# A change to a kernel

A Trainium2 kernel in Tile for eight cores. Each change is traced through the code before it is run; then its result is given, and at the end why.

## The inputs

From the reference program:

~~~python
D_MODEL = 1024
BATCH = 1
SEQ = 2048
DEPTH = 1
N_META = 16
ATT_HEAD_DIM = 128
ATT_HEADS = D_MODEL // ATT_HEAD_DIM
ATT_WIDTH = ATT_HEADS * ATT_HEAD_DIM
LRU_WIDTH = D_MODEL
LRU_BLOCK_DIM = 64
LRU_BLOCKS = LRU_WIDTH // LRU_BLOCK_DIM
MIX_WIDTH = ATT_WIDTH + LRU_WIDTH
IN_WIDTH = 4 * ATT_WIDTH + 2 * LRU_WIDTH
CONV_WIDTH = 4
LRU_C = 8.0
Q_BLOCK = 128
RMS_EPS = 1e-6
kernel_name = "hymba_stickbreak_rglru_hybrid"
_drawn_inputs = setup_float32
def setup_float32(seed: int = 0) -> dict:
    key = jax.random.key(0)
    ks = jax.random.split(key, 16)
    f32 = jnp.float32
    x = jax.random.normal(ks[0], (BATCH, SEQ, D_MODEL), f32)
    meta_tokens = jax.random.normal(ks[1], (N_META, D_MODEL), f32)
    pre_g = 1.0 + 0.02 * jax.random.normal(ks[2], (DEPTH, D_MODEL), f32)
    post_g = 1.0 + 0.02 * jax.random.normal(ks[3], (DEPTH, D_MODEL), f32)
    w_in = jax.random.normal(ks[4], (DEPTH, D_MODEL, IN_WIDTH), f32) * D_MODEL ** -0.5
    w_out = jax.random.normal(ks[5], (DEPTH, MIX_WIDTH, D_MODEL), f32) * MIX_WIDTH ** -0.5
    att_out_g = 1.0 + 0.02 * jax.random.normal(ks[6], (DEPTH, ATT_WIDTH), f32)
    lru_out_g = 1.0 + 0.02 * jax.random.normal(ks[7], (DEPTH, LRU_WIDTH), f32)
    conv_w = jax.random.normal(ks[8], (DEPTH, CONV_WIDTH, LRU_WIDTH), f32) * CONV_WIDTH ** -0.5
    conv_b = 0.1 * jax.random.normal(ks[9], (DEPTH, LRU_WIDTH), f32)
    gate_a_w = jax.random.normal(ks[10], (DEPTH, LRU_BLOCKS, LRU_BLOCK_DIM, LRU_BLOCK_DIM), f32) * LRU_BLOCK_DIM ** -0.5
    gate_a_b = 0.1 * jax.random.normal(ks[11], (DEPTH, LRU_WIDTH), f32)
    gate_x_w = jax.random.normal(ks[12], (DEPTH, LRU_BLOCKS, LRU_BLOCK_DIM, LRU_BLOCK_DIM), f32) * LRU_BLOCK_DIM ** -0.5
    gate_x_b = 0.1 * jax.random.normal(ks[13], (DEPTH, LRU_WIDTH), f32)
    a_c = jax.random.uniform(ks[14], (DEPTH, LRU_WIDTH), f32, 0.9, 0.999)
    a0 = a_c ** (1.0 / LRU_C)
    lru_lambda = jnp.log(a0) - jnp.log1p(-a0)
    return {"x": x, "meta_tokens": meta_tokens, "pre_g": pre_g, "post_g": post_g,
            "w_in": w_in, "w_out": w_out, "att_out_g": att_out_g, "lru_out_g": lru_out_g,
            "conv_w": conv_w, "conv_b": conv_b, "gate_a_w": gate_a_w, "gate_a_b": gate_a_b,
            "gate_x_w": gate_x_w, "gate_x_b": gate_x_b, "lru_lambda": lru_lambda}
def setup_float32(seed=0):
    import zlib
    import numpy as np
    out = dict(_drawn_inputs(seed))
    spreads = {}
    factors = {'pre_g': 2.768,
     'post_g': 4.242,
     'att_out_g': 5.473,
     'lru_out_g': 5.939,
     'gate_a_b': 5.026,
     'gate_x_b': 3.06}
    for name, (base, spread) in spreads.items():
        noise = np.random.default_rng([zlib.crc32(name.encode()), seed]).standard_normal(out[name].shape)
        drawn = base * np.exp(spread * noise) if base else spread * noise
        out[name] = __import__('jax').numpy.asarray(drawn.astype(out[name].dtype))
    for name, factor in factors.items():
        out[name] = (out[name] * factor).astype(out[name].dtype)
    return out
def setup_inputs():
    return {k: jnp.asarray(v).astype(jnp.bfloat16) for k, v in setup_float32(0).items()}
~~~

## The kernel

This version passes the check below.

~~~python
import ml_dtypes
import numpy as np
import concourse.bass as bass
from concourse import mybir
F32 = mybir.dt.float32
BF = mybir.dt.bfloat16
A = mybir.ActivationFunctionType
O = mybir.AluOpType
AX = mybir.AxisListType
ALL = ("core_a", "core_b", "hbm")
G = [list(range(8))]
EPS = 1e-6
NWARM = 12
SCALE = float(1.0 / np.sqrt(128.0).astype(np.float32))
def input_shard_spec():
    return {
        "conv_w": (None, None, ALL),
        "conv_b": (None, ALL),
        "gate_a_b": (None, ALL),
        "gate_x_b": (None, ALL),
        "lru_lambda": (None, ALL),
        "att_out_g": (None, ALL),
        "lru_out_g": (None, ALL),
        "gate_a_w": (None, ALL, None, None),
        "gate_x_w": (None, ALL, None, None),
    }
PIECES = ((0, 4), (4, 2), (6, 1), (7, 1))
def shape_of(p):
    T = 32 * PIECES[p][1]
    return T, 128 // T, 8 * T
COL = {1: 0, 2: 512, 3: 768}
def piece_of(i):
    j = i // 2
    p = next(p for p, (a, n) in enumerate(PIECES) if j < a + n)
    return p, 4 * (i % 2), 32 * (j - PIECES[p][0])
def kernel(tc, ins, outs):
    nc = tc.nc
    out = outs[0][0]
    x = ins["x"][0]
    with (
        tc.sbuf_pool(name="const", bufs=1) as cp,
        tc.sbuf_pool(name="work", bufs=2) as wp,
        tc.psum_pool(name="ps", bufs=2) as ps,
    ):
        ident_d = nc.inline_tensor(np.eye(128).astype(ml_dtypes.bfloat16), name="ident_d")
        qi = np.arange(128)
        mask_np = np.where(qi[None, :] < qi[:, None], 0.0, -1e30).astype(ml_dtypes.bfloat16)
        mask_d = nc.inline_tensor(mask_np, name="mask_d")
        same = [qi[None, :] % t == qi[:, None] % t for t in (64, 32)]
        gm_d = nc.inline_tensor(np.concatenate(same, axis=1).astype(np.float32), name="gm_d")
        pid = nc.sync.partition_id()
        xloc = cp.tile([128, 4, 1024], BF, name="xloc", tag="rt")
        ident = cp.tile([128, 128], BF, name="ident")
        for b, n in ((0, 1), (1, 1), (2, 2)):
            nc.scalar.dma_start(
                out=xloc[:, b : b + n], in_=x[128 * b : 128 * (b + n), :].rearrange("(b p) d -> p b d", p=128)
            )
            if b == 0:
                nc.scalar.dma_start(out=ident[:], in_=ident_d[:])
        rows = cp.tile([32, 128], BF, name="rows")
        nc.vector.memset(rows[:], 0.0)
        nc.scalar.dma_start(out=rows[0:8, :], in_=ins["pre_g"][0].rearrange("(a p) -> a p", p=128))
        xres0 = cp.tile([128, 1024], BF, name="xres0")
        xres1 = cp.tile([128, 1024], BF, name="xres1")
        xown = [xres0[:]] + [xres1[:, COL[p] : COL[p] + shape_of(p)[2]] for p in (1, 2, 3)]
        def load_own(p):
            T, G_, N = shape_of(p)
            for j in range(PIECES[p][1]):
                for g in range(G_):
                    k = g * T + 32 * j
                    nc.sync.dma_start(
                        out=xown[p][k : k + 32, :],
                        in_=x[bass.ds(pid * 32 + 256 * (PIECES[p][0] + j), 32), g * N : g * N + N],
                    )
        prow = cp.tile([32, 128], BF, name="prow")
        nc.vector.memset(prow[:], 0.0)
        nc.gpsimd.dma_start(out=prow[8:12, :], in_=ins["conv_w"][0])
        for j, n in enumerate(["conv_b", "gate_a_b", "gate_x_b", "lru_lambda", "att_out_g", "lru_out_g"]):
            nc.gpsimd.dma_start(out=prow[12 + j : 13 + j, :], in_=ins[n][:, :])
        win = cp.tile([128, 8, 6, 128], BF, name="win")
        wv = ins["w_in"][0].rearrange("(a p) c -> p a c", p=128)
        def load_win(g):
            nc.sync.dma_start(out=win[:, :, g, :], in_=wv[:, :, bass.ds(pid * 128 + g * 1024, 128)])
        xg2 = wp.tile([128, 2048], BF, name="xg2", tag="yl")
        xg = xg2[:, 0:1024]
        nc.sync.dma_start(out=xg, in_=x[bass.ds(pid * 128 + 512, 128), :])
        load_win(0)
        load_win(1)
        xsh2 = wp.tile([128, 2048], BF, name="xsh2", tag="yl")
        xsh, xsh_h = xsh2[:, 0:1024], xsh2[:, 1024:1536]
        nc.sync.dma_start(out=xsh, in_=x[bass.ds((pid // 2) * 128 + 1536, 128), :])
        nc.sync.dma_start(out=xsh_h, in_=x[bass.ds((pid // 2) * 128 + 1536, 128), bass.ds((pid % 2) * 512, 512)])
        xm = wp.tile([16, 1024], BF, name="xm", tag="om", bufs=4)
        nc.sync.dma_start(out=xm[:, 0:1024], in_=ins["meta_tokens"][:, :])
        load_win(2)
        load_win(3)
        load_win(4)
        load_win(5)
        mask = cp.tile([128, 128], BF, name="mask")
        nc.sync.dma_start(out=mask[:], in_=mask_d[:])
        gw = {}
        for n in ("gate_a_w", "gate_x_w"):
            t = cp.tile([128, 128], BF, name=n)
            nc.vector.memset(t[:], 0.0)
            nc.sync.dma_start(out=t[0:64, 0:64], in_=ins[n][0, 0])
            nc.sync.dma_start(out=t[64:128, 64:128], in_=ins[n][0, 1])
            gw[n] = t
        for p in range(4):
            load_own(p)
        pg = cp.tile([128, 1024], BF, name="pg")
        nc.sync.dma_start(out=pg[:], in_=ins["post_g"][0:1, :].broadcast_to([128, 1024]))
        mhalf = cp.tile([128, 1], F32, name="mhalf")
        nc.vector.memset(mhalf[:], -0.5)
        eps8 = cp.tile([128, 1], F32, name="eps8")
        nc.vector.memset(eps8[:], EPS / 8)
        epsv = cp.tile([128, 1], F32, name="epsv")
        nc.vector.memset(epsv[:], EPS)
        ones = cp.tile([128, 1], BF, name="ones")
        nc.vector.memset(ones[:], 1.0)
        u03 = cp.tile([128, 2, 4096], BF, name="u03", tag="u03")
        u0 = u03[:, 0].rearrange("p (a b t) -> p a b t", a=8, b=4)
        ag = [
            cp.tile([128, 8, 8, 128], BF, name="ag0", tag="ag0")[:],
            u03[:, 1].rearrange("p (r a t) -> p r a t", r=8, a=4),
        ]
        uTm = cp.tile([128, 8, 128], BF, name="uTm")
        nc.gpsimd.memset(uTm[:], 0.0)
        def rstd(msum, q):
            r = wp.tile([128, 1], F32, name="rs_r", tag="rs_r", bufs=4)
            nc.gpsimd.tensor_tensor(out=r[q, :], in0=msum, in1=mhalf[q, :], op=O.pow)
            return r
        def norm_sq(src, n, on_act=True):
            sq = wp.tile([n, 1024], BF, name="sq", tag="sq")
            ss = wp.tile([n, 1], F32, name="ss", tag="ss", bufs=4)
            if on_act:
                nc.scalar.activation(sq[:], src, A.Square, accum_out=ss[:])
            else:
                nc.vector.scalar_tensor_tensor(
                    out=sq[:], in0=src, scalar=1.0, in1=src, op0=O.mult, op1=O.mult, accum_out=ss[:]
                )
            return ss
        def norm_root(ss, n):
            r = wp.tile([n, 1], F32, name="nr", tag="nr", bufs=4)
            nc.scalar.activation(r[:], ss[:], A.Sqrt, scale=1.0 / 1024.0, bias=epsv[0:n, :])
            return r
        def norm_x(src, r, n, na=8):
            nc.vector.reciprocal(out=r[:], in_=r[:])
            xs = wp.tile([n, 1024], BF, name="xs", tag="xs")
            nc.vector.tensor_scalar(out=xs[:, 0 : na * 128], in0=src, scalar1=r[:, 0:1], scalar2=None, op0=O.mult)
            pt = ps.tile([128, 8, 128], BF, name="pt", tag="wT")
            for a in range(na):
                nc.tensor.transpose(pt[:, a, 0:n], xs[:, a * 128 : (a + 1) * 128], ident[0:n, 0:n])
            return pt
        def norm_out(pt, dst, n, na=8):
            nc.vector.tensor_copy(out=dst, in_=pt[:, 0:na, 0:n])
        def gather(p, un):
            with tc.collective(replica_groups=G, shared_outs=[ag[p]], sems=1, stream=f"ag{p}") as cc:
                inc = cc.remote_dma_broadcast_einops(
                    ag[p].rearrange("p r a t -> p r (a t)"),
                    un[:].rearrange("p a t -> p (a t)"),
                    remote_sem=cc.sems[0],
                    repeat="R p f -> S p R f",
                )
                cc.wait_inc(cc.sems[0], inc, acquire=[ag[p]])
        preg = cp.tile([128, 8], BF, name="preg")
        def scale_win(g, eng):
            eng.tensor_tensor(
                out=win[:, :, g, :],
                in0=win[:, :, g, :],
                in1=preg[:].unsqueeze(2).broadcast_to([128, 8, 128]),
                op=O.mult,
            )
        prm = cp.tile([128, 32], F32, name="prm")
        conv_b, ga_b, gx_b, lam, att_g, lru_g = (prm[:, 12 + j : 13 + j] for j in range(6))
        cdiag = cp.tile([128, 4, 128], BF, name="cdiag")
        c8 = cp.tile([128, 1], F32, name="c8")
        c8n = cp.tile([128, 1], F32, name="c8n")
        sp = cp.tile([128, 1], F32, name="sp")
        def params():
            prm_ps = ps.tile([128, 32], BF, name="prm_ps", tag="mm")
            nc.tensor.transpose(prm_ps[:], prow[:], ident[0:32, 0:32])
            nc.vector.tensor_copy(out=prm[:], in_=prm_ps[:])
            nc.vector.tensor_scalar(out=sp[:], in0=lam, scalar1=-1.0, scalar2=None, op0=O.mult)
            nc.vector.tensor_tensor(out=sp[:], in0=sp[:], in1=lam, op=O.max)
            nc.scalar.activation(sp[:], sp[:], A.Sigmoid)
            nc.scalar.activation(sp[:], sp[:], A.Ln)
            nc.vector.scalar_tensor_tensor(out=sp[:], in0=lam, scalar=0.0, in1=sp[:], op0=O.min, op1=O.add)
            nc.vector.tensor_scalar(out=c8[:], in0=sp[:], scalar1=-8.0, scalar2=None, op0=O.mult)
            nc.vector.tensor_scalar(out=c8n[:], in0=sp[:], scalar1=8.0, scalar2=None, op0=O.mult)
            for j in range(4):
                nc.vector.tensor_scalar(
                    out=cdiag[:, j], in0=ident[:], scalar1=prm[:, 8 + j : 9 + j], scalar2=None, op0=O.mult
                )
        wout = cp.tile([128, 16, 1024], BF, name="wout")
        wo = ins["w_out"][0].rearrange("(a p) c -> p a c", p=128)
        def load_wout():
            for h in range(2):
                nc.vector.tensor_copy(out=wout[:, 8 * h, 0:2], in_=ag[1][:, 7, 3, 126:128])
                nc.sync.dma_start(out=wout[:, h * 8 : (h + 1) * 8], in_=wo[:, h * 8 : (h + 1) * 8])
        NP = 17 * 128
        kT = cp.tile([128, NP], BF, name="kT")
        qT = cp.tile([128, 2048], BF, name="qT")
        v = cp.tile([128, 17, 128], BF, name="v")
        ga = cp.tile([128, 2048], BF, name="ga")
        gl = cp.tile([128, 2048], BF, name="gl")
        xl = cp.tile([128, 4 + 2064], BF, name="xl")
        nc.vector.memset(xl[:, 0:3], 0.0)
        def u(g, a):
            if g == 0:
                return u0[:, a]
            if g == 3:
                return ag[1][:, a // 4 :: 2, a % 4, :]
            return ag[0][:, 4 * (g - 1) : 4 * g, a, :]
        def ub(g, b, a):
            if g == 0:
                return u0[:, a, b]
            if g == 3:
                return ag[1][:, 2 * b + a // 4, a % 4, :]
            return ag[0][:, 4 * (g - 1) + b, a, :]
        def proj(which, g, use):
            p = ps.tile([128, 512], F32, name="mm", tag="mm")
            for a in range(8):
                nc.tensor.matmul(p[:], lhsT=win[:, a, which, :], rhs=u(g, a), start=a == 0, stop=a == 7)
                if a % 2 == 1 and a < 7:
                    yield
            use(p)
            yield
        def proj_meta(which):
            p = ps.tile([128, 16], F32, name="mm", tag="mm")
            for a in range(8):
                nc.tensor.matmul(p[:], lhsT=win[:, a, which, :], rhs=uTm[:, a, 112:128], start=a == 0, stop=a == 7)
            return p
        def proj_q(g):
            cp_ = nc.scalar.copy if g < 3 else nc.vector.tensor_copy
            return proj(0, g, lambda p: cp_(qT[:, g * 512 : (g + 1) * 512], p[:]))
        def proj_k(g):
            cp_ = nc.scalar.copy if g < 3 else nc.vector.tensor_copy
            return proj(1, g, lambda p: cp_(kT[:, 128 + g * 512 : 128 + (g + 1) * 512], p[:]))
        def proj_x(g):
            return proj(4, g, lambda p: nc.scalar.copy(xl[:, 19 + g * 512 : 19 + (g + 1) * 512], p[:]))
        def proj_v(g):
            p = ps.tile([128, 4, 128], F32, name="mm", tag="mm")
            for b in range(4):
                for a in range(8):
                    nc.tensor.matmul(p[:, b], lhsT=ub(g, b, a), rhs=win[:, a, 2, :], start=a == 0, stop=a == 7)
                if b < 3:
                    yield
            nc.vector.tensor_copy(out=v[:, 1 + 4 * g : 5 + 4 * g], in_=p[:])
            yield
        def gate(which, g, dst, gvec):
            def use(p):
                s = wp.tile([128, 512], BF, name="sg", tag="sg")
                nc.scalar.activation(s[:], p[:], A.Sigmoid)
                nc.vector.scalar_tensor_tensor(
                    out=dst[:, g * 512 : (g + 1) * 512], in0=p[:], scalar=gvec, in1=s[:], op0=O.mult, op1=O.mult
                )
            return proj(which, g, use)
        def gate_a(g):
            return gate(3, g, ga, att_g)
        def gate_l(g):
            return gate(5, g, gl, lru_g)
        mA = [cp.tile([128, 8, 16 * n + 1], F32, name=f"mA{p}") for p, (_, n) in enumerate(PIECES)]
        mL = [cp.tile([128, 8, 65 + 2 * p], F32, name=f"mL{p}") for p in range(2)]
        class Unit:
            def __init__(self, i, hi, first):
                self.i, self.hi, self.first = i, hi, first
                self.c1 = hi // 128
                self.c0 = max(0, self.c1 - 8)
                self.last = self.c0 == 0
        def units_of(i):
            hi, first = 128 * (i + 2), True
            while hi > 0:
                yield Unit(i, hi, first)
                hi, first = hi - 1024, False
        carry = {}
        def stage_z(U):
            i, hi, base = U.i, U.hi, U.c0 * 128
            prev = None if U.first else carry[i]
            w = U.w = wp.tile([128, 1024], BF, name="w", tag="w", bufs=5)
            if U.last:
                nc.gpsimd.memset(w[:, 0:112], 0.0)
            P = wp.tile([128, 1026], F32, name="P", tag="P", bufs=3)
            n1 = hi - base
            if prev is None:
                nc.gpsimd.memset(P[:, n1 : n1 + 1], 1.0)
            else:
                (nc.vector if i == 15 and U.last else nc.gpsimd).tensor_copy(out=P[:, n1 : n1 + 1], in_=prev)
            for s in range(2):
                lo = max(112, base, hi - 512)
                n, l = hi - lo, lo - base
                if n <= 0:
                    break
                om = wp.tile([128, 520], F32, name="om", tag="om", bufs=4)
                z = ps.tile([128, 512], F32, name="z", tag="z")
                diag = U.first and s == 0
                nc.tensor.matmul(z[:, 0:n], lhsT=qT[:, i * 128 : (i + 1) * 128], rhs=kT[:, lo:hi], start=True, stop=not diag)
                if diag:
                    nc.tensor.matmul(z[:, n - 128 : n], lhsT=ident[:], rhs=mask[:], start=False, stop=True)
                nc.scalar.activation(om[:, 0:n], z[:, 0:n], A.Sigmoid, scale=-SCALE)
                nc.vector.tensor_tensor_scan(
                    out=P[:, l : l + n][:, ::-1],
                    data0=om[:, 0:n][:, ::-1],
                    data1=om[:, 0:n][:, ::-1],
                    initial=1.0 if prev is None else prev,
                    op0=O.mult,
                    op1=O.min,
                )
                eng = nc.vector if i == 15 and (U.last or (s == 1 and not U.first)) else nc.gpsimd
                eng.tensor_tensor(out=w[:, l : l + n], in0=P[:, l + 1 : l + n + 1], in1=P[:, l : l + n], op=O.subtract)
                prev = P[:, l : l + 1]
                hi = lo
            carry[i] = prev
        def stage_t(U):
            n = U.c1 - U.c0
            pt = ps.tile([128, 8, 128], BF, name="wT_ps", tag="wT")
            for c in range(n):
                nc.tensor.transpose(pt[:, c], U.w[:, c * 128 : (c + 1) * 128], ident[:])
            U.wt = wp.tile([128, 8, 128], BF, name="wt", tag="wt", bufs=3)
            if U.i == 15 and n == 8 and not U.first:
                nc.vector.tensor_copy(out=U.wt[:, 0:4], in_=pt[:, 0:4])
                nc.scalar.copy(U.wt[:, 4:8], pt[:, 4:8])
            elif U.i >= 12 and (U.i < 15 or U.first):
                nc.scalar.copy(U.wt[:, 0:n], pt[:, 0:n])
            else:
                nc.vector.tensor_copy(out=U.wt[:, 0:n], in_=pt[:, 0:n])
        oacc = {}
        def stage_v(U):
            i, n = U.i, U.c1 - U.c0
            if U.first:
                oacc[i] = ps.tile([128, 128], F32, name="o", tag="o")
            o = oacc[i]
            for c in range(n):
                nc.tensor.matmul(
                    o[:], lhsT=v[:, U.c0 + c], rhs=U.wt[:, c], start=U.first and c == 0, stop=U.last and c == n - 1
                )
            if U.last:
                finish(o[:], i)
        pending = []
        def finish(o_ap, i):
            p, s0, t0 = piece_of(i)
            m = mA[p]
            T2 = 16 * PIECES[p][1]
            sq = wp.tile([128, 128], BF, name="osq", tag="osq")
            nc.scalar.activation(sq[:], o_ap, A.Square, scale=1.0 / 32.0)
            nc.vector.tensor_tensor(
                out=m[:, s0 : s0 + 4, t0 // 2 : t0 // 2 + 16].bitcast(BF),
                in0=o_ap.rearrange("p (k t) -> p k t", k=4),
                in1=ga[:, i * 128 : (i + 1) * 128].rearrange("p (k t) -> p k t", k=4),
                op=O.mult,
            )
            if i % 2 == 1 and i // 2 in [j for j, _ in PIECES[:3]]:
                announce(rA[p], m)
            if i == 13:
                nc.vector.tensor_copy(out=rA[3][:, 0, 0:1], in_=m[:, s0, t0 // 2 : t0 // 2 + 1])
            def sums():
                s = ps.tile([128, 4], F32, name="ss_ps", tag="o")
                T, G_, _ = shape_of(p)
                for g in range(G_):
                    q = slice(g * T + t0, g * T + t0 + 32)
                    for j in range(4):
                        nc.tensor.matmul(
                            s[q, j : j + 1],
                            lhsT=sq[:, j * 32 : (j + 1) * 32],
                            rhs=ones[:],
                            start=True,
                            stop=True,
                            tile_position=(0, q.start),
                        )
                rows_ = [slice(0, 128)] if T == 32 else [slice(g * T + t0, g * T + t0 + 32) for g in range(G_)]
                for q in rows_:
                    if i == 15:
                        nc.scalar.activation(m[q, s0 : s0 + 4, T2], s[q, 0:4], A.Identity, bias=eps8[:])
                    else:
                        nc.vector.tensor_scalar(out=m[q, s0 : s0 + 4, T2], in0=s[q, 0:4], scalar1=EPS / 8, scalar2=None, op0=O.add)
                if i % 2 == 1 and i // 2 in [j + n - 1 for j, n in PIECES]:
                    exchange(mA[p], rA[p], f"A{p}")
            pending.append(sums)
        def meta_k():
            p = proj_meta(1)
            nc.vector.tensor_copy(out=kT[:, 112:128], in_=p[:])
        def meta_x():
            p = proj_meta(4)
            nc.vector.tensor_copy(out=xl[:, 3:19], in_=p[:])
            yield
        def meta_v():
            p = ps.tile([128, 128], F32, name="mm", tag="mm")
            for a in range(8):
                nc.tensor.matmul(p[:], lhsT=uTm[:, a, :], rhs=win[:, a, 2, :], start=a == 0, stop=a == 7)
            nc.vector.tensor_copy(out=v[:, 0], in_=p[:])
        rt = cp.tile([128, 2064], F32, name="rt", tag="rt")
        it = cp.tile([128, 2064], BF, name="it")
        xc = cp.tile([128, 2064], BF, name="xc")
        av = cp.tile([128, 2064], F32, name="av")
        def lru_pieces(g):
            return ([(0, 16)] if g == 0 else []) + [(16 + g * 512, 512)]
        def lru_conv(g):
            for lo, n in lru_pieces(g):
                p = ps.tile([128, 512], F32, name="mm", tag="mm")
                for j in range(4):
                    nc.tensor.matmul(p[:, 0:n], lhsT=cdiag[:, j], rhs=xl[:, lo + j : lo + j + n], start=j == 0, stop=j == 3)
                nc.scalar.activation(xc[:, lo : lo + n], p[:, 0:n], A.Identity, bias=conv_b)
                yield
        def lru_gate(g):
            for lo, n in lru_pieces(g):
                for nm, dst, b in (("gate_a_w", av, ga_b), ("gate_x_w", it, gx_b)):
                    p = ps.tile([128, 512], F32, name="mm", tag="mm")
                    nc.tensor.matmul(p[:, 0:n], lhsT=gw[nm][:], rhs=xc[:, lo : lo + n], start=True, stop=True)
                    nc.scalar.activation(dst[:, lo : lo + n], p[:, 0:n], A.Sigmoid, bias=b)
                    if dst is av and n == 512:
                        yield
                nc.scalar.activation(rt[:, lo : lo + n], av[:, lo : lo + n], A.Tanh, scale=c8[:, 0:1])
                nc.gpsimd.tensor_tensor(out=it[:, lo : lo + n], in0=it[:, lo : lo + n], in1=xc[:, lo : lo + n], op=O.mult)
                yield
        def lru_core():
            sl = [slice(j * 520, min(j * 520 + 520, 2064)) for j in range(4)]
            nc.scalar.activation(av[:], av[:], A.Exp, scale=c8n[:, 0:1])
            yield
            for c in sl:
                a2 = wp.tile([128, 520], F32, name="a2", tag="om", bufs=4)
                N = c.stop - c.start
                if c.start < 1040:
                    nc.scalar.activation(a2[:, 0:N], av[:, c], A.Square)
                else:
                    nc.gpsimd.tensor_tensor(out=a2[:, 0:N], in0=av[:, c], in1=av[:, c], op=O.mult)
                nc.vector.scalar_tensor_tensor(
                    out=rt[:, c], in0=a2[:, 0:N], scalar=1.0, in1=rt[:, c], op0=O.add, op1=O.mult
                )
                yield
            nc.scalar.activation(rt[:], rt[:], A.Sqrt)
            tb = wp.tile([128, 1], F32, name="warm", tag="warm", bufs=1)
            nc.scalar.activation(tb[:], rt[:, 2063:2064], A.Sigmoid)
            yield
            fin = lru_finish(0)
            for c in sl:
                eng = nc.gpsimd if c.start else nc.vector
                eng.tensor_tensor(out=rt[:, c], in0=rt[:, c], in1=it[:, c], op=O.mult)
                nc.vector.tensor_tensor_scan(
                    out=rt[:, c],
                    data0=av[:, c],
                    data1=rt[:, c],
                    initial=0.0 if c.start == 0 else rt[:, c.start - 1 : c.start],
                    op0=O.mult,
                    op1=O.add,
                )
                if c.start >= 520:
                    next(fin, 0)
                yield
            yield from fin
        def lru_finish(p):
            yield
            m = mL[p]
            sq = wp.tile([128, 1024], BF, name="lsq", tag="sq")
            c = p * 1024
            h = rt[:, 16 + c : 16 + c + 1024].rearrange("p (j s t) -> p j s t", j=4, t=32)
            nc.scalar.activation(sq[:].rearrange("p (s j t) -> p j s t", j=4, t=32), h, A.Square, scale=1.0 / 32.0)
            for j in range(4):
                nc.gpsimd.tensor_tensor(
                    out=m[:, :, 16 * j : 16 * j + 16].bitcast(BF),
                    in0=h[:, j],
                    in1=gl[:, c + 256 * j : c + 256 * j + 256].rearrange("p (s t) -> p s t", t=32),
                    op=O.mult,
                )
            announce(rL[p], m)
            yield
            s = ps.tile([128, 8, 3], F32, name="ss_ps", tag="mm" if p else "z")
            if p == 0:
                for i in range(8):
                    nc.tensor.matmul(
                        s[:, i, 0:1], lhsT=sq[:, i * 128 : (i + 1) * 128], rhs=ones[:], start=True, stop=True
                    )
                nc.vector.tensor_scalar(out=m[:, :, 64], in0=s[:, :, 0], scalar1=EPS / 8, scalar2=None, op0=O.add)
            else:
                for i in range(8):
                    for k in (1, 2, 3):
                        T, G_, _ = shape_of(k)
                        o = i * 128 + 32 * (PIECES[k][0] - 4)
                        for g in range(G_):
                            nc.tensor.matmul(
                                s[g * T : g * T + T, i, k - 1 : k],
                                lhsT=sq[:, o : o + T],
                                rhs=ones[:],
                                start=True,
                                stop=True,
                                tile_position=(0, g * T),
                            )
                nc.vector.tensor_scalar(out=m[:, :, 64:67], in0=s[:], scalar1=EPS / 8, scalar2=None, op0=O.add)
            exchange(m, rL[p], f"L{p}")
            yield
        rA = [cp.tile([128, 8, 16 * n + 1], F32, name=f"rA{p}") for p, (_, n) in enumerate(PIECES)]
        rL = [cp.tile([128, 8, 65 + 2 * p], F32, name=f"rL{p}") for p in range(2)]
        def announce(r, m):
            nc.vector.tensor_copy(out=r[:, 0, 0:1], in_=m[:, 0, 0:1])
        def exchange(m, r, name):
            with tc.collective(replica_groups=G, shared_outs=[r[:]], sems=1, stream=name) as cc:
                inc = cc.remote_dma_broadcast_einops(r[:], m[:], remote_sem=cc.sems[0], rearrange="R p S f -> S p R f")
                cc.wait_inc(cc.sems[0], inc, acquire=[r[:]])
        ALLP = slice(0, 128)
        def scale_of(r, col):
            ss = wp.tile([128, 1], F32, name="tot", tag="tot")
            nc.vector.tensor_reduce(out=ss[:], in_=r[:, :, col], axis=AX.X, op=O.add)
            return rstd(ss[:], ALLP)
        ys = {}
        fins = {}
        lates = {}
        def load_late():
            t = cp.tile([128, 2068], BF, name="late", tag="xl")
            lates[1], lates[2] = t[:, 0:512], t[:, 512:768]
            lates[3] = lates[2]
            gm = t[:, 768:1280].bitcast(F32)
            lates["gm"] = {64: gm[:, 0:128], 32: gm[:, 128:256]}
            nc.sync.dma_start(out=gm, in_=gm_d[:])
            for p in (1, 2):
                T, G_, N = shape_of(p)
                for g in range(G_):
                    nc.sync.dma_start(
                        out=lates[p][g * T : g * T + T, :],
                        in_=ins["post_g"][0:1, g * N : g * N + N].broadcast_to([T, N]),
                    )
        def y_of(p):
            i = min(p, 1)
            if i not in ys:
                ys[i] = wp.tile([128, 1024], F32, name=f"y{i}", tag="yl")
            return ys[i][:] if p == 0 else ys[i][:, COL[p] : COL[p] + shape_of(p)[2]]
        def out_mm(pl, r, off, p, w0, c0, n):
            T, G_, N = shape_of(p)
            for s in range(8):
                for g in range(G_):
                    nc.tensor.matmul(
                        pl[g * T : g * T + T, 0:n],
                        lhsT=r[:, s, off : off + T // 2].bitcast(BF),
                        rhs=wout[:, w0 + s, g * N + c0 : g * N + c0 + n],
                        start=s == 0,
                        stop=s == 7,
                        **({} if G_ == 1 else dict(tile_position=(0, g * T))),
                    )
                if s % 2 == 1 and s < 7 and (n == 512 or s == 3):
                    yield
        def out_first(p, r, w0, col):
            with tc.high_priority():
                rs = scale_of(r, col)
            y = y_of(p)
            for c0 in (0, 512):
                pl = ps.tile([128, 512], F32, name="mm", tag="mm")
                yield from out_mm(pl, r, 0, p, w0, c0, 512)
                with tc.high_priority():
                    nc.vector.tensor_scalar(out=y[:, c0 : c0 + 512], in0=pl[:], scalar1=rs[:, 0:1], scalar2=None, op0=O.mult)
                yield
        def out_lru1():
            r = rL[1]
            with tc.high_priority():
                lates["rsa"] = scale_of(rA[1], 32)
                tot = wp.tile([128, 3], F32, name="tot3", tag="tot3", bufs=1)
                nc.vector.tensor_reduce(
                    out=tot[:], in_=r[:, :, 64:67].rearrange("p s k -> p k s"), axis=AX.X, op=O.add
                )
                rs = wp.tile([128, 3], F32, name="rs3", tag="rs3", bufs=1)
                nc.gpsimd.tensor_tensor(out=rs[:], in0=tot[:], in1=mhalf[:].broadcast_to([128, 3]), op=O.pow)
            pb = ps.tile([128, 512], F32, name="mm", tag="mm")
            yield from out_mm(pb, r, 0, 1, 8, 0, 512)
            with tc.high_priority():
                nc.scalar.activation(y_of(1), pb[:], A.Copy, scale=rs[:, 0:1])
            yield
            pc = ps.tile([128, 512], F32, name="mm", tag="mm")
            yield from out_mm(pc[:, 0:256], r, 32, 2, 8, 0, 256)
            yield
            yield from out_mm(pc[:, 256:512], r, 48, 3, 8, 0, 256)
            with tc.high_priority():
                nc.scalar.activation(y_of(2), pc[:, 0:256], A.Copy, scale=rs[:, 1:2])
                nc.scalar.activation(y_of(3), pc[:, 256:512], A.Copy, scale=rs[:, 2:3])
            yield
        def out_last(p, r, w0, col, wait=0):
            T, G_, N = shape_of(p)
            with tc.high_priority():
                rs = lates["rsa"] if p == 1 else scale_of(r, col)
            y = y_of(p)
            sq = wp.tile([128, 1024], BF, name="ysq", tag="sq")
            ss = wp.tile([128, 2], F32, name="yss", tag="yss")
            pgp = pg[:] if p == 0 else lates[p]
            for c0 in range(0, N, 512):
                n = min(512, N)
                cs = slice(c0, c0 + n)
                pl = ps.tile([128, 512], F32, name="mm", tag="mm")
                yield from out_mm(pl, r, 0, p, w0, c0, n)
                with tc.high_priority():
                    nc.vector.scalar_tensor_tensor(
                        out=y[:, cs], in0=pl[:, 0:n], scalar=rs[:, 0:1], in1=y[:, cs], op0=O.mult, op1=O.add
                    )
                    k = c0 // 512
                    nc.scalar.activation(sq[:, cs], y[:, cs], A.Square, scale=1.0 / 32.0, accum_out=ss[:, k : k + 1])
                    if G_ == 1:
                        nc.vector.tensor_tensor(out=y[:, cs], in0=y[:, cs], in1=pgp[:, cs], op=O.mult)
                yield
            m = wp.tile([128, 1], F32, name="ym", tag="rs_m")
            if G_ == 1:
                with tc.high_priority():
                    nc.vector.tensor_scalar(
                        out=m[:], in0=ss[:, 0:1], scalar1=ss[:, 1:2], scalar2=EPS, op0=O.add, op1=O.add
                    )
            else:
                for _ in range(wait):
                    yield
                tot = ps.tile([128, 4], F32, name="tot_ps", tag="z")
                nc.tensor.matmul(tot[:, 0:1], lhsT=lates["gm"][T], rhs=ss[:, 0:1], start=True, stop=True)
                with tc.high_priority():
                    nc.vector.tensor_scalar(out=m[:], in0=tot[:, 0:1], scalar1=EPS, scalar2=None, op0=O.add)
                    yg = y if p == 1 else ys[1][:, COL[p] - COL[2] : COL[p] - COL[2] + N]
                    nc.vector.tensor_tensor(out=yg, in0=y, in1=pgp, op=O.mult)
                    y = yg
            with tc.high_priority():
                r = wp.tile([128, 1], F32, name="yr", tag="rs_r", bufs=4)
                nc.gpsimd.tensor_tensor(out=r[:], in0=m[:], in1=mhalf[:], op=O.pow)
                rest = wp.tile([128, 1024], BF, name="res", tag="xs")
                res = rest[:, 0:N]
                nc.vector.scalar_tensor_tensor(out=res, in0=y, scalar=r[:, 0:1], in1=xown[p], op0=O.mult, op1=O.add)
                if min(p, 1) not in fins:
                    fins[min(p, 1)] = cp.tile([128, 8192], BF, name=f"fin{min(p, 1)}", tag=("ag0", "u03")[min(p, 1)])
                c = 0 if p == 0 else 8 * COL[p]
                fin = fins[min(p, 1)][:, c : c + 8 * N].rearrange("p (r d) -> p r d", r=8)
                halves = [slice(0, 64), slice(64, 128)] if p == 3 else [slice(0, 128)]
                for h in halves:
                    with tc.collective(replica_groups=G, shared_outs=[fin[h]], sems=1, stream=f"f{p}{h.start}") as cc:
                        inc = cc.remote_dma_broadcast_einops(
                            fin[h], res[h], remote_sem=cc.sems[0], repeat="R p f -> S p R f"
                        )
                        cc.wait_inc(cc.sems[0], inc, acquire=[fin[h]])
            j0, n = PIECES[p]
            for j in range(n):
                for g in range(G_):
                    k = g * T + 32 * j
                    nc.sync.dma_start(
                        out=out[256 * (j0 + j) : 256 * (j0 + j) + 256, g * N : g * N + N].rearrange("(r t) d -> t r d", t=32),
                        in_=fin[k : k + 32],
                    )
            yield
        def run(gens):
            for g in gens:
                for _ in g:
                    pass
        def sums_now():
            while pending:
                pending.pop(0)()
        def chain(*gs):
            for g in gs:
                yield from g
        def weave(a, b):
            for _ in a:
                yield
                if next(b, 0) is None:
                    yield
            yield from b
        def mix(a, *bs):
            for b in bs:
                for k, _ in enumerate(b):
                    yield
                    if k % 2 == 1:
                        next(a, 0)
            for _ in a:
                pass
        ENG = mybir.EngineType
        with tc.manual_schedule(engines={ENG.PE, ENG.Activation, ENG.DVE, ENG.Pool}):
            warm = wp.tile([128, 1], F32, name="warm", tag="warm", bufs=1)
            nc.scalar.activation(warm[:], epsv[:], A.Sqrt)
            dummy = wp.tile([128, 512], BF, name="dummy", tag="sg")
            nc.vector.memset(dummy[:], 0.0)
            wps = ps.tile([128, 512], F32, name="wps", tag="mm")
            for _ in range(NWARM):
                nc.tensor.matmul(wps[:], lhsT=dummy[:, 0:128], rhs=dummy[:], start=True, stop=True)
            L = [xloc[:, b] for b in range(4)]
            ss, r, pt = [None] * 4, [None] * 4, [None] * 4
            ss[0] = norm_sq(L[0], 128)
            ss[1] = norm_sq(L[1], 128, on_act=False)
            r[0] = norm_root(ss[0], 128)
            r[1] = norm_root(ss[1], 128)
            ss[2] = norm_sq(L[2], 128)
            r[2] = norm_root(ss[2], 128)
            prm_ps = ps.tile([128, 32], BF, name="prm_ps", tag="mm")
            nc.tensor.transpose(prm_ps[:], rows[:], ident[0:32, 0:32])
            pt[0] = norm_x(L[0], r[0], 128)
            pt[1] = norm_x(L[1], r[1], 128)
            nc.vector.tensor_copy(out=preg[:], in_=prm_ps[:, 0:8])
            scale_win(0, nc.gpsimd)
            norm_out(pt[0], u0[:, :, 0], 128)
            ss[3] = norm_sq(L[3], 128)
            r[3] = norm_root(ss[3], 128)
            pt[2] = norm_x(L[2], r[2], 128)
            norm_out(pt[1], u0[:, :, 1], 128)
            ssg = norm_sq(xg, 128)
            rg = norm_root(ssg, 128)
            pt[3] = norm_x(L[3], r[3], 128)
            norm_out(pt[2], u0[:, :, 2], 128)
            ptg = norm_x(xg, rg, 128)
            norm_out(pt[3], u0[:, :, 3], 128)
            un0 = wp.tile([128, 8, 128], BF, name="un", tag="wt", bufs=3)
            norm_out(ptg, un0[:], 128)
            gather(0, un0)
            scale_win(1, nc.gpsimd)
            ssh = norm_sq(xsh, 128)
            rh = norm_root(ssh, 128)
            ssm = norm_sq(xm[:, 0:1024], 16)
            rm = norm_root(ssm, 16)
            run([proj_q(0)])
            pth = norm_x(xsh_h, rh, 128, na=4)
            scale_win(2, nc.vector)
            un1 = wp.tile([128, 4, 128], BF, name="un", tag="wt", bufs=3)
            norm_out(pth, un1[:], 128, na=4)
            gather(1, un1)
            run([proj_k(0)])
            ptm = norm_x(xm[:, 0:1024], rm, 16)
            norm_out(ptm, uTm[:, :, 112:128], 16)
            scale_win(3, nc.gpsimd)
            run([proj_v(0)])
            params()
            meta_k()
            meta_v()
            scale_win(4, nc.gpsimd)
            scale_win(5, nc.gpsimd)
        load_wout()
        fill = [
            [gate_a(0), proj_q(1), proj_k(1), proj_v(1), gate_a(1)],
            [proj_q(2), proj_k(2), meta_x(), proj_x(0), proj_x(1), lru_conv(0)]
            + [weave(proj_v(2), chain(lru_gate(0), lru_conv(1))), weave(gate_a(2), lru_gate(1))],
            [proj_x(2), proj_x(3), weave(gate_l(0), chain(lru_conv(2), lru_conv(3)))]
            + [weave(gate_l(1), lru_gate(2)), weave(proj_q(3), lru_gate(3))],
            [lru_finish(1), out_last(0, rL[0], 8, 64), gate_a(3), out_lru1(), out_last(1, rA[1], 0, 32, 99)],
        ]
        COUNT = [20, 33, 26, 32]
        with tc.manual_schedule(engines={ENG.PE, ENG.SP}):
            LAG = 3
            units = [[U for i in range(4 * g, 4 * g + 4) for U in units_of(i)] for g in range(4)]
            flat = []
            for g in range(4):
                flow = (None for f in fill[g] for _ in f)
                n = len(units[g])
                done = 0
                for k, U in enumerate(units[g]):
                    flat.append(U)
                    want = (k + 1) * COUNT[g] // n
                    mid = (done + want) // 2
                    while done < mid and next(flow, 0) is None:
                        done += 1
                    old = flat[-1 - LAG] if len(flat) > LAG and not hasattr(flat[-1 - LAG], "wt") else None
                    if old:
                        stage_t(old)
                    stage_z(U)
                    if U is units[3][-1]:
                        run([flow])
                    while done < want and next(flow, 0) is None:
                        done += 1
                    sums_now()
                    if old:
                        stage_v(old)
                if g < 3:
                    for _ in flow:
                        pass
                if g == 2:
                    load_late()
                    block = mix(lru_core(), proj_k(3), proj_v(3), out_first(0, rA[0], 0, 64), gate_l(2), gate_l(3))
                    drain = flat[-LAG:]
                    late = None
                    for k, _ in enumerate(block):
                        if k % 4 == 2 and drain:
                            U = drain.pop(0)
                            stage_t(U)
                            late = U
                        if k % 4 == 0 and k > 2 and late is not None:
                            stage_v(late)
                            late = None
                            sums_now()
            wps = ps.tile([128, 512], F32, name="wps2", tag="mm")
            def keep(n):
                for _ in range(n):
                    nc.tensor.matmul(wps[:], lhsT=ident[:], rhs=wout[:, 0, 0:512], start=True, stop=True)
            a, b, c = flat[-LAG:]
            run([flow])
            stage_t(a)
            sums_now()
            keep(2)
            stage_t(b)
            stage_v(a)
            stage_t(c)
            keep(1)
            stage_v(b)
            stage_v(c)
            keep(1)
            with tc.high_priority():
                sums_now()
            late = out_last(2, rA[2], 0, 16)
            next(late)
            next(late)
            run([late])
            keep(5)
            run([out_last(3, rA[3], 0, 16)])
~~~

## The check

Each version is built for the chip and then run in the instruction-level simulator with its race detector on. The run must end, and the outputs must be finite and agree with the reference within bounds. A version can fail by a data race, a semaphore race, a deadlock, NaN or inf, wrong values, a read of memory that it has not written, or a refusal by the build. The simulator fills memory that was never written with NaN and refuses most reads of bytes that still belong to an earlier tile. Tile gives a tile its slot at its first write; tiles of one tag take their slots in the order in which the code first writes them, while other ready work may be reordered; a deadlock over slots is found when the kernel is built.

## Change 1, to the kernel above

~~~diff
--- before.py
+++ after.py
@@ -654,8 +654,6 @@
                     yield
                     if k % 2 == 1:
                         next(a, 0)
-            for _ in a:
-                pass
         ENG = mybir.EngineType
         with tc.manual_schedule(engines={ENG.PE, ENG.Activation, ENG.DVE, ENG.Pool}):
             warm = wp.tile([128, 1], F32, name="warm", tag="warm", bufs=1)
@@ -715,15 +713,16 @@
             scale_win(4, nc.gpsimd)
             scale_win(5, nc.gpsimd)
         load_wout()
+        core = lru_core()
         fill = [
             [gate_a(0), proj_q(1), proj_k(1), proj_v(1), gate_a(1)],
             [proj_q(2), proj_k(2), meta_x(), proj_x(0), proj_x(1), lru_conv(0)]
             + [weave(proj_v(2), chain(lru_gate(0), lru_conv(1))), weave(gate_a(2), lru_gate(1))],
             [proj_x(2), proj_x(3), weave(gate_l(0), chain(lru_conv(2), lru_conv(3)))]
             + [weave(gate_l(1), lru_gate(2)), weave(proj_q(3), lru_gate(3))],
-            [lru_finish(1), out_last(0, rL[0], 8, 64), gate_a(3), out_lru1(), out_last(1, rA[1], 0, 32, 99)],
+            [weave(gate_l(2), core), gate_l(3), lru_finish(1), out_last(0, rL[0], 8, 64), gate_a(3), out_lru1(), out_last(1, rA[1], 0, 32, 99)],
         ]
-        COUNT = [20, 33, 26, 32]
+        COUNT = [20, 33, 26, 44]
         with tc.manual_schedule(engines={ENG.PE, ENG.SP}):
             LAG = 3
             units = [[U for i in range(4 * g, 4 * g + 4) for U in units_of(i)] for g in range(4)]
@@ -754,7 +753,7 @@
                         pass
                 if g == 2:
                     load_late()
-                    block = mix(lru_core(), proj_k(3), proj_v(3), out_first(0, rA[0], 0, 64), gate_l(2), gate_l(3))
+                    block = mix(core, proj_k(3), proj_v(3), out_first(0, rA[0], 0, 64))
                     drain = flat[-LAG:]
                     late = None
                     for k, _ in enumerate(block):
~~~

### Trace

1. The diff, hunk by hunk.
 - `mix` loses its tail `for _ in a: pass`, so `a` may leave it unfinished.
 - `core = lru_core()` is one generator object, made before `fill`.
 - `fill[3]` gains `weave(gate_l(2), core), gate_l(3)` in front. It touches PSUM tags "mm" and "z", tags "sg" and "sq", columns 1024:2048 of `gl`, and the L0 exchange.
 - `COUNT[3]` goes from 32 to 44.
 - `block` takes `core` and loses both `gate_l` calls.

2. How far does `core` get inside `mix`? `proj_k(3)` yields at a=1,3,5 and after `use`: 4. `proj_v(3)` yields 3+1=4. `out_first` yields (3+1) for each of two c0: 8. `if k % 2 == 1: next(a, 0)` gives 2+2+4 = 8 advances.
 `lru_core` yields after Exp (1), after each of four a2 slices (5), after Sqrt (6), and after each of four scans (10). Eight advances therefore end after the scans of 0:520 and 520:1040, with `fin` at its first bare `yield`.

3. Does the drain of three units still finish? The block now yields 16 times, k=0..15. `stage_t` runs at k=2, 6, 10 and `stage_v` at k=4, 8, 12. All three are served, so `drain` is empty before group 3.

4. Does `core` finish in `weave`? Flow yield 1 is `gate_l(2)`. Core advance 9 scans 1040:1560 and runs `fin` through `announce(rL[0], m)`; its `h` needs rt 16:1040, already scanned. That is yield 2. Yield 3 is the gate. Advance 10 scans 1560:2064, and `fin` reaches `exchange(m, rL[0], "L0")`: yield 4. The next advance ends core (`yield from fin` finds it spent), and its 0 adds no yield. Yields 5 and 6 are the gate. The total is 6, and core is complete.

5. Are the consumers of this work behind it? `lru_finish(1)` reads `gl[:, 1024:2048]` and rt up to 2064. `gate_l(2)`, `gate_l(3)` and all scans precede it in the flow. `out_last(0, rL[0], 8, 64)` follows the L0 exchange. Both orders hold.

6. Can the "z" tile of `lru_finish(0)`, now among `stage_z` tiles, block PE? Its matmuls need `sq`, from Square of rt, whose scans come earlier in the code. Its slot is freed by the `tensor_scalar` into `m`, and the other z slots by Sigmoid. None of these waits on later PE work, so no cycle appears. Tag "mm" holds one open gate tile there, while core takes none.

7. What does the longer flow do to work that follows by count? Yields in group 3: weave 6, `gate_l(3)` to 10, `lru_finish(1)` 3 to 13, `out_last(0)` (4+4+1) to 22, `gate_a(3)` to 26, `out_lru1` 8 to 34, then `out_last(1)`. The write of `ga[:, 1536:2048]` is in `use(p)`, after the third yield of `gate_a(3)`, so it is emitted only on the advance to yield 26.

8. Who reads `ga[:, 1536:...]` first? Units of group 3: i=12 has hi=1792 then 768 (indices 0, 1); i=13 has 2; i=14 has 2; i=15 has 2176, 1152, 128. That makes n=9. With LAG=3, `old = flat[-1 - LAG]` at k=4 is index 1: i=12, c1=6, c0=0, `last` true. `stage_v(old)` then calls `finish(o[:], 12)`, which reads `in1=ga[:, i * 128 : (i + 1) * 128]`, columns 1536:1664.

9. Is `gate_a(3)` done by then? `want = (k + 1) * COUNT[g] // n` at k=4 is 220//9 = 24. Then `while done < want` stops at 24, which is the second yield inside `gate_a(3)`, after the matmul a=3. `stage_v(old)` comes next in the same trip. The read is written two yields ahead of its writer.
 Before the change want was 160//9 = 17 and `gate_a(3)` ended at 3+9+4 = 16, so one yield of margin existed. At k=5 want is 29, so `finish(13)` and later are safe; only i=12 is hit.

10. Could anything else have filled those columns? `ga` is a bufs=1 tile with its own tag, and its only writers are `gate_a(0..3)`, 512 columns each. Columns 1536:1664 have had no write. Tile follows dependencies in the order of the code, so the later write becomes a write after this read and cannot supply it.

11. Weighing: ordering, slots and exchange L0 hold. The certain fault on every schedule is `finish(12)` multiplying by unwritten `ga[:, 1536:1664]`. The fill there is NaN, which would spread through mA[2] into the output, but the unwritten read comes first. The forecast is failure by reading never-written memory, with NaN as its visible alternative.

Verdict before the run: it reads memory that it has not written, or goes out of bounds (chance of passing: 3 in 100).

### Result

The version read memory that it had not written, or went out of bounds.

~~~text
concourse.bass_interp.WorkerFailure: Worker process crashed during simulation: 1 (exit code 1), 2 (exit code 1), 3 (exit code 1), 5 (exit code 1), 6 (exit code 1), 7 (exit code 1), 8 (exit code 1)
Worker 1 raised RuntimeError: Attempt to read data for sbuf tensor ga_189 (id: 37) accessed memory that's uninitialized
(The other workers' errors are in this exception's `raised`, and on stderr.)
~~~

## Trying a fix

Step 9 found this fault: the tensor `ga_189` of worker 1's message is `ga`, read by `finish` for i=12 at k=4, where `COUNT[3]` = 44 gives 24. The repair must reach yield 26; 47 is the least count that does, since 235 // 9 = 26.

~~~diff
--- before.py
+++ after.py
@@ -723,5 +723,5 @@
             [weave(gate_l(2), core), gate_l(3), lru_finish(1), out_last(0, rL[0], 8, 64), gate_a(3), out_lru1(), out_last(1, rA[1], 0, 32, 99)],
         ]
-        COUNT = [20, 33, 26, 44]
+        COUNT = [20, 33, 26, 47]
         with tc.manual_schedule(engines={ENG.PE, ENG.SP}):
             LAG = 3
~~~

With 47 the wants are 5, 10, 15, 20, 26, 31, 36, 41 and 47, so the fourth yield of `gate_a(3)`, and with it the write of `ga`, comes before `stage_v(old)` at k=4. No tile is added. `out_last(1)` still sits in its 99 waits until the last `stage_z`, so its "z" tile comes after all of those. The remaining risk is a race from the moved `core`, hidden by the first fault; none shows in the code. Chance of passing: 86 in 100.

The patched version passed the check.

The pass confirms that with `COUNT[3]` at 47 `ga` is written before the read at k=4; the patched version was not run on a chip. It cures the fault and keeps every hunk of the change, raising only its count. Group 3's flow advances sooner, and the margin is nil: `want` is exactly 26, so one more yield ahead of `gate_a(3)` would need a new count. That pacing is the place to harden.

## Why change 1 failed

The deciding rule is Tile's, not the chip's: it orders accesses by the traced code, so the writer must be traced before the reader, and a later write only waits behind the read. Before change 1 the pacing alone protected these columns, with a margin of one yield. A chip would be harmed too, since i=12 would be multiplied by bytes this kernel had not yet written (not run).

The trace in hindsight. The forecast was right. Steps 7 to 9 decided it, and recounted they hold, as do the eight core advances in `mix`, the six yields of the weave and the 16 yields of the block. The result settles that `ga` is read unwritten; that the columns are those of i=12 is inferred from the code. The patched version leaves the generators of steps 2 to 6 as the change placed them, and its pass shows that they brought no fault at 47; at 44 those orderings rest on the code. No second fault showed, and no step rested on a left-out line.

To carry over. When generators are inserted ahead of a producer in a queue drained by a per-trip count, recount the yield at which the producer's write is traced and compare it with the count reached when the first reader of those columns is traced.
